# A change to a kernel

A Trainium2 kernel in raw Bass. Each change is traced through the code before it is run; then its result is given, and at the end why.

## The inputs

From the reference program:

~~~python
D_MODEL = 1024
BATCH = 1
SEQ = 512
DEPTH = 1
HEAD_DIM = 64
N_HEADS_SB = 8
N_HEADS_FOX = 8
D_SB = N_HEADS_SB * HEAD_DIM
D_FOX = N_HEADS_FOX * HEAD_DIM
D_FF = 2816
CONV_WIDTH = 3
Q_BLOCK = 128
LN_EPS = 1e-5
DEEPNORM_ALPHA = (2.0 * DEPTH) ** 0.25
DEEPNORM_BETA = (8.0 * DEPTH) ** -0.25
FORGET_BIAS_MEAN = 3.0
SPLIT_SIZES = (D_SB, D_SB, D_SB, D_FOX, D_FOX, D_FOX, N_HEADS_FOX, D_MODEL, D_MODEL)
SPLIT_POINTS = tuple(int(v) for v in np.cumsum(SPLIT_SIZES)[:-1])
N_IN = int(sum(SPLIT_SIZES))
kernel_name = 'hybrid_stickbreak_fox_convglu_deepnorm'
_drawn_inputs = setup_inputs
def setup_inputs(seed: int = 0) -> dict:
    key = jax.random.key(seed)
    ks = jax.random.split(key, 16)
    f32 = jnp.float32
    x = jax.random.normal(ks[0], (BATCH, SEQ, D_MODEL), f32)
    col_scale = np.ones((N_IN,), np.float32)
    bounds = (0,) + SPLIT_POINTS + (N_IN,)
    for idx in (2, 5):
        col_scale[bounds[idx]:bounds[idx + 1]] = DEEPNORM_BETA
    bias_offset = np.zeros((N_IN,), np.float32)
    bias_offset[bounds[6]:bounds[7]] = FORGET_BIAS_MEAN
    w_in = jax.random.normal(ks[1], (DEPTH, D_MODEL, N_IN), f32) * D_MODEL ** -0.5 * jnp.asarray(col_scale)
    b_in = 0.02 * jax.random.normal(ks[2], (DEPTH, N_IN), f32) + jnp.asarray(bias_offset)
    w_proj_sb = jax.random.normal(ks[3], (DEPTH, D_SB, D_MODEL), f32) * D_SB ** -0.5 * DEEPNORM_BETA
    w_proj_fox = jax.random.normal(ks[4], (DEPTH, D_FOX, D_MODEL), f32) * D_FOX ** -0.5 * DEEPNORM_BETA
    w_out = jax.random.normal(ks[5], (DEPTH, D_MODEL, D_MODEL), f32) * D_MODEL ** -0.5 * DEEPNORM_BETA
    ln1_g = 1.0 + 0.02 * jax.random.normal(ks[6], (DEPTH, D_MODEL), f32)
    ln1_b = 0.02 * jax.random.normal(ks[7], (DEPTH, D_MODEL), f32)
    w_up = jax.random.normal(ks[8], (DEPTH, D_MODEL, 2 * D_FF), f32) * D_MODEL ** -0.5
    w_conv = jax.random.normal(ks[9], (DEPTH, CONV_WIDTH, D_FF), f32) * CONV_WIDTH ** -0.5
    b_conv = 0.02 * jax.random.normal(ks[10], (DEPTH, D_FF), f32)
    w_down = jax.random.normal(ks[11], (DEPTH, D_FF, D_MODEL), f32) * D_FF ** -0.5 * DEEPNORM_BETA
    ln2_g = 1.0 + 0.02 * jax.random.normal(ks[12], (DEPTH, D_MODEL), f32)
    ln2_b = 0.02 * jax.random.normal(ks[13], (DEPTH, D_MODEL), f32)
    return {'x': x, 'w_in': w_in, 'b_in': b_in, 'w_proj_sb': w_proj_sb,
            'w_proj_fox': w_proj_fox, 'w_out': w_out, 'ln1_g': ln1_g, 'ln1_b': ln1_b,
            'w_up': w_up, 'w_conv': w_conv, 'b_conv': b_conv, 'w_down': w_down,
            'ln2_g': ln2_g, 'ln2_b': ln2_b}
def setup_inputs(seed=0):
    import zlib
    import numpy as np
    out = dict(_drawn_inputs(seed))
    spreads = {}
    factors = {'ln1_b': 2.741, 'b_conv': 8.0, 'ln2_g': 2.892, 'ln2_b': 2.747}
    for name, (base, spread) in spreads.items():
        noise = np.random.default_rng([zlib.crc32(name.encode()), seed]).standard_normal(out[name].shape)
        drawn = base * np.exp(spread * noise) if base else spread * noise
        out[name] = __import__('jax').numpy.asarray(drawn.astype(out[name].dtype))
    for name, factor in factors.items():
        out[name] = (out[name] * factor).astype(out[name].dtype)
    return out
~~~

## The kernel

This version passes the check below. Parts that the changes do not touch are left out, as marked.

~~~python
import concourse.bass as bass
from concourse import mybir
from contextlib import ExitStack
P = 128
D_MODEL = 1024
SEQ = 512
HEAD_DIM = 64
D_SB = 512
D_FOX = 512
N_FORGET = 8
D_FF = 2816
CONV_WIDTH = 3
LN_EPS = 1e-5
ALPHA = 2.0 ** 0.25
KB = D_MODEL // P
SB = SEQ // P
FB = D_FF // P
# ... lines 18 to 24 left out
def fills_of_halves():
    fills, gate = [], 0
# ... lines 27 to 37 left out
FILLS = fills_of_halves()
# ... lines 39 to 49 left out
        last = fill_banks[-1][-1]
# ... lines 51 to 54 left out
FILL_BANKS, MIXED_BANKS = banks_of_halves()
QK_BLOCK = {(h // 2 + 1, index): FIRST[h] + k for h in range(HALVES) for k, (kind, index) in enumerate(FILLS[h])
            if kind == "qk"}
N_MERGE = FIRST[HALVES]
N_UP = N_MERGE + KB
N_DOWN = N_UP + 2 * FB
# ... lines 61 to 69 stand in the diff
COL_CW = COL_F + 1
COL_CB = COL_CW + CONV_WIDTH * FB
COL_SEL = COL_CB + FB
COL_MASK = COL_SEL + 6
N_COLS = COL_MASK + N_FORGET
# ... lines 75 to 78 left out
def layer(nc, xT, x_tok, w_stream, w_out, cols, rows, square, out):
    f32, f32r, bf16 = mybir.dt.float32, mybir.dt.float32r, mybir.dt.bfloat16
    ACT, ALU, AX = mybir.ActivationFunctionType, mybir.AluOpType, mybir.AxisListType
    ds = bass.ds
    K = 1024
    area_w = (nc.sbuf_base + 63) // 64 * 64
    area_x, area_o, area_g = area_w + 32 * K, area_w + 64 * K, area_w + 96 * K
    area_a, area_c = area_w + 128 * K, area_w + 198 * K
    assert area_c + 5952 + 4 * K <= nc.sbuf_usable_end
    def at(name, shape, dt, offset):
        return nc.alloc_sbuf_tensor_at(name, shape, dt, offset=offset)
    w_raw = at("w_raw", [P, W_SLOTS, 1024], f32, area_w)
    w_lo = at("w_lo", [P, W_SLOTS, 1024], f32r, area_w)
    w_hi = at("w_hi", [P, W_SLOTS, 1024], f32r, area_w + 16 * K)
# ... lines 93 to 143 left out
    wout_lo = at("wout_lo", [P, KB, D_MODEL], f32r, area_a + 32 * K)
    mg_t = at("mg_t", [P, 2, SEQ], f32, area_a + 64 * K)
    warm = at("warm", [P, SEQ], bf16, area_a)
    aT = at("aT", [P, FB, SEQ], f32, area_a)
    conv = at("conv", [P, 2, SEQ], f32, area_a + 44 * K)
    gelu = at("gelu", [P, 2, SEQ], f32, area_a + 48 * K)
    s_at = {m: area_x + 8 * K * (m - 1) for m in range(1, 5)}
# ... lines 151 to 160 stand in the diff
    ident = at("ident", [P, P], f32, area_c + 2048 + 576)
    ident_bf = at("ident_bf", [P, P], bf16, area_c + 2624 + 1536)
    mask_bf = at("mask_bf", [P, 2, P], bf16, area_c + 2624 + 1792)
    sb_mask = at("sb_mask", [P, 2, P], f32, area_c + 2624 + 512)
    fx_mask = at("fx_mask", [P, SEQ], f32, area_g + 26 * K)
    small = area_c + 2624 + 2816
# ... lines 167 to 179 left out
    def plain(ap):
        return ap.bitcast(f32)
    with ExitStack() as ctx:
        ps = ctx.enter_context(nc.psum_tensor("ps", [P, 8 * 512], f32))
# ... lines 184 to 186 left out
        def sem(name):
            return ctx.enter_context(nc.semaphore(name))
        raw_in = [sem(f"raw_in{i}") for i in range(W_SLOTS)]
# ... lines 190 to 198 left out
        hi_ready, lo_ready = sem("hi_ready"), sem("lo_ready")
        wout_hi_done, wout_split = sem("wout_hi_done"), sem("wout_split")
        block_done = sem("block_done")
# ... lines 202 to 230 left out
                                                                sem("ln_halved"), sem("ln_scale"))
        ln_gained, ln_done = sem("ln_gained"), sem("ln_done")
        x1_turned, x1_hi_done, x1_split = sem("x1_turned"), sem("x1_hi_done"), sem("x1_split")
        cv_biased, cv_one, cv_done, gelu_done = sem("cv_biased"), sem("cv_one"), sem("cv_done"), sem("gelu_done")
# ... lines 235 to 241 stand in the diff
        FREE_MERGE = 4
        FREE_ACT = 2
        block = ctx.enter_context(nc.Block())
        def rows_of(e):
            return slice(HEAD_DIM * e, HEAD_DIM * (e + 1))
# ... lines 247 to 251 left out
            r = rows_of(e)
            return (sb_q, sb_k, fx_q)[j][e][r, :] if j < 3 else k_bias_rows[r, e, :]
        def f_columns(tile, half_):
            return tile[:, N_F % 4, :].rearrange("p (k c) -> p k c", c=P)[:, :, HEAD_DIM * half_:HEAD_DIM * (half_ + 1)]
# ... lines 256 to 263 stand in the diff
            return f % W_SLOTS if f < FB - 1 else W_SLOTS
        @block.sync
        def _(sp):
            def load(n, slot):
                sp.dma_start(w_raw[:, slot, :], w_stream[ds(n, 1), :, :].rearrange("o p c -> p (o c)")
                             if not isinstance(n, int) else w_stream[n, :, :]).then_inc(raw_in[slot], 16)
            def load_x(k):
                sp.dma_start(xT_raw[:, k, :], xT[k, :, :]).then_inc(x_in[k], 16)
            sp.dma_start(xT_raw[:, 0, :], xT[0, :, :]).then_inc(x_in[0], 16)
            sp.dma_start(w_raw[:, 0, 0:512], w_stream[0, :, 0:512]).then_inc(first_in, 16)
            sp.dma_start(w_raw[:, 0, 512:1024], w_stream[0, :, 512:1024]).then_inc(raw_in[0], 16)
# ... lines 275 to 279 left out
            sp.dma_start(col[:], cols).then_inc(const_in, 16)
            sp.dma_start(ident[:], square[:, 0, :]).then_inc(const_in, 16)
            sp.dma_start(sq_raw[:], square).then_inc(const_in, 16)
            sp.dma_start(vb_row[:], rows[0, :].partition_broadcast(P)).then_inc(vb_in, 16)
            def load_row(r):
                sp.dma_start(ln_rows[:, r, :], rows[1 + r, :].partition_broadcast(P)).then_inc(row_in[r], 16)
            def load_when_free(n):
                sp.wait_ge(block_done, n - (W_SLOTS - 1))
                load(n, n % W_SLOTS)
            def stack(b):
                for e in range(2):
                    own, other = rows_of(e), other_rows(e)
                    q, k = (sb_q[e], sb_k[e]) if b == 0 else (fx_q[e], fx_k[e])
                    k_other = k_lo[own, :] if b == 0 else k_bias_rows[own, e, :]
                    sp.dma_start(plain(q[other, :]), plain(q[own, :])).then_inc(stack_in[b], 16)
                    sp.dma_start(plain(k[other, :]), plain(k_other)).then_inc(stack_in[b], 16)
            for n in range(W_SLOTS, N_PAIR + 3):
                load_when_free(n)
                if n == N_PAIR + 2:
                    sp.wait_ge(qk_split, 2)
                    stack(0)
            for h in range(HALVES):
                pair = (h + 1) // 2
                for k in range(len(FILLS[h])):
                    load_when_free(FIRST[h] + 3 + k)
                    if h == 0 and k == 0:
                        sp.wait_ge(qk_split, 4)
                        stack(1)
                    if h % 2 == 1 and h < TAIL and k >= 2:
                        sp.wait_ge(qk_split, pair * 4 + 2 * (k - 1))
                        stack(k - 2)
            load_when_free(N_MERGE + 3)
            sp.wait_ge(fx_mixed, HALVES)
            for k in range(KB):
                if k == 3:
                    sp.wait_ge(o_split[0], HALVES)
                    sp.wait_ge(o_split[1], HALVES)
                sp.dma_start(wout_raw[:, k, :], w_out[P * k:P * (k + 1), :]).then_inc(wout_in[k], 16)
                if k % 2 == 1:
                    load_when_free(N_MERGE + 4 + k // 2)
            for s in range(SB):
                load_when_free(N_UP + s)
                sp.wait_ge(merged, FREE_MERGE + 2 * s + 2)
                sp.dma_start(x1[:, s, :], x_tok[P * s:P * (s + 1), :]).then_inc(tok_in[s], 16)
# ... lines 324 to 333 stand in the diff
            for n in range(N_UP + 4 + 4 * n_loop, N_DOWN + 4):
                load_when_free(n)
            for r in range(2, 4):
                load_row(r)
            sp.wait_ge(block_done, N_DOWN)
            for k in range(RESIDENT):
                sp.dma_start(r_raw[:, k, :], w_stream[N_RESIDENT + k, :, :]).then_inc(last_in[k], 16)
            n_loop = (N_RESIDENT - N_DOWN - 4) // 4
            with sp.Fori(0, n_loop) as i:
                for j in range(4):
                    sp.wait_ge(block_done, 4 * i + (N_DOWN + 1 + j))
# ... lines 345 to 347 left out
            for s in range(SB):
                for half_ in range(2):
                    cs = slice(512 * half_, 512 * (half_ + 1))
                    sp.wait_ge(ln_done, 2 * (SB + s) + half_ + 1)
                    sp.dma_start(out[P * s:P * (s + 1), cs], x1[:, s, cs]).then_inc(stored, 16)
            sp.wait_ge(stored, 16 * 2 * SB)
        @block.gpsimd
        def _(pool):
            def low(n, slot):
                pool.wait_ge(hi_ready, n + 1)
                for half_ in range(2):
                    cs = slice(512 * half_, 512 * (half_ + 1))
                    lo = nc.gpsimd.tensor_tensor(w_lo[:, slot, cs], w_raw[:, slot, cs], plain(w_hi[:, slot, cs]),
                                                 ALU.subtract)
                lo.then_inc(lo_ready, 1)
            def v_low(pair):
                for b in range(2):
                    pool.wait_ge(v_hi_done, pair * 2 + (b + 1))
                    nc.gpsimd.tensor_tensor(v_parts[:, b, :, :, 1, :], v_of_pair(pair, b),
                                            plain(v_parts[:, b, :, :, 0, :]), ALU.subtract).then_inc(v_split, 1)
# ... lines 368 to 372 left out
            pool.wait_ge(hi_ready, N_F + 1)
            nc.gpsimd.tensor_tensor(f_columns(w_hi, 1), f_columns(w_raw, 1), plain(f_columns(w_hi, 0)),
                                    ALU.subtract).then_inc(lo_ready, 1)
# ... lines 376 to 385 left out
            with pool.Fori(0, 2) as i:
                for j in range(4):
                    d = 4 * i + j
                    low(4 * i + (N_MERGE + 2 + j), (N_MERGE + 2 + j) % 4)
                    pool.wait_ge(wout_hi_done, d + 1)
                    row_block = (slice(None), ds(d, 1))
                    nc.gpsimd.tensor_tensor(wout_lo[row_block].rearrange("p o c -> p (o c)"),
# ... lines 393 to 429 stand in the diff
                    low(4 * i + (first + j), (first + j) % 4)
            for n in range(first + 4 * n_loop, N_RESIDENT):
                low(n, n % 4)
            for k in range(RESIDENT):
                pool.wait_ge(hi_ready, N_RESIDENT + k + 1)
                nc.gpsimd.tensor_tensor(r_lo[:, k, :], r_raw[:, k, :], plain(r_hi[:, k, :]),
                                        ALU.subtract).then_inc(lo_ready, 1)
        @block.scalar
        def _(act):
# ... lines 439 to 442 left out
            def arrived(n, slot, turn):
                act.wait_ge(raw_in[slot], turn * 16 + 16)
            def high(n, slot, turn, used):
                arrived(n, slot, turn)
                if used is not None:
                    act.wait_ge(block_done, used)
                nc.scalar.activation(w_hi[:, slot, :], w_raw[:, slot, :], ACT.Copy).then_inc(hi_ready, 1)
            def high_in_order(n):
                high(n, n % 4, n // 4, n - 3 if n >= 4 else None)
            table(SET_LN_EXP)
            for k in range(KB):
                act.wait_ge(x_in[k], 16)
                nc.scalar.activation(xT_hi[:, k, :], xT_raw[:, k, :], ACT.Copy).then_inc(xhi_ready, 1)
# ... lines 456 to 459 left out
                nc.scalar.activation(w_hi[:, 0, 512:1024], w_raw[:, 0, 512:1024], ACT.Copy).then_inc(hi_ready, 1)
            arrived(N_F, N_F % 4, N_F // 4)
            act.wait_ge(block_done, N_F - 3)
            nc.scalar.activation(f_columns(w_hi, 0), f_columns(w_raw, 0), ACT.Copy).then_inc(hi_ready, 1)
            for n in range(N_F + 1, N_F + 4):
                high_in_order(n)
            act.wait_ge(block_done, N_F + 1)
            for e in range(2):
                nc.scalar.activation(f_swap[rows_of(e), :], ps[other_rows(e), 0:SEQ], ACT.Copy).then_inc(f_swapped, 1)
# ... lines 469 to 497 left out
            def read_fill(h, k):
                kind, index = FILLS[h][k]
# ... lines 500 to 510 left out
            def half(h):
# ... lines 512 to 554 left out
                for b, mixed in ((1, fx_mixed), (0, sb_mixed)):
                    place = 512 * MIXED_BANKS[h][b]
# ... lines 557 to 573 left out
            for d in range(KB):
                for b in range(2):
                    gate = g_all[:, d + KB * b, :]
                    nc.scalar.activation(gate, gate, ACT.Sigmoid).then_inc(gated, 1)
                high_in_order(N_MERGE + d + 3)
                act.wait_ge(wout_in[d], 16)
                nc.scalar.activation(wout_hi[:, d, :], wout_raw[:, d, :], ACT.Copy).then_inc(wout_hi_done, 1)
# ... lines 581 to 589 left out
            def x1_high(s):
                for half_ in range(2):
                    act.wait_ge(x1_turned, 2 * s + half_ + 1)
                    nc.scalar.activation(x1T_hi[:, 4 * half_:4 * half_ + 4, P * s:P * (s + 1)],
                                         bank(2 * s + half_).rearrange("p (k c) -> p k c", c=P),
                                         ACT.Copy).then_inc(x1_hi_done, 1)
# ... lines 596 to 601 left out
            def a_high(f, slot):
                act.wait_ge(act_ready, f + (FREE_ACT + 1))
                if not isinstance(f, int) or W_SLOTS <= f < FB - 1:
                    act.wait_ge(block_done, f + (N_DOWN - W_SLOTS + 1))
                nc.scalar.activation(a_hi[:, slot, :], aT[:, ds(f, 1), :].rearrange("p o c -> p (o c)"),
                                     ACT.Copy).then_inc(a_hi_done, 1)
            def gate_conv(f, j):
                act.wait_ge(act_ready, f + 1)
                nc.scalar.activation(conv[:, j, :], bank(2 * j), ACT.Identity,
                                     bias=col[:, ds(COL_CB + f, 1)],
                                     scale=col[:, ds(f * CONV_WIDTH + (COL_CW + CONV_WIDTH - 1), 1)]
                                     ).then_inc(cv_biased, 1)
            def gate_gelu(f, j):
                act.wait_ge(cv_done, f + 1)
                nc.scalar.activation(gelu[:, j, :], conv[:, j, :], ACT.Gelu).then_inc(gelu_done, 1)
            def plain_up(f):
                act.wait_ge(block_done, N_UP + 2 * f + 1)
                gate_conv(f, f % 2)
                gate_gelu(f, f % 2)
# ... lines 621 to 664 stand in the diff
            plain_up(0)
            x_sum_high(2)
            high_in_order(N_UP + 5)
            high_in_order(N_UP + 6)
            plain_up(1)
            x_sum_high(3)
            high_in_order(N_UP + 7)
            plain_up(2)
# ... lines 673 to 688 stand in the diff
            plain_up(FB - 2)
            high_in_order(N_DOWN + 1)
            high_in_order(N_DOWN + 2)
            plain_up(FB - 1)
            table(SET_LN_EXP)
# ... lines 694 to 696 left out
            n_loop = (N_RESIDENT - N_DOWN - 5) // 4
# ... lines 698 to 703 left out
            for k in range(RESIDENT):
                act.wait_ge(last_in[k], 16)
                nc.scalar.activation(r_hi[:, k, :], r_raw[:, k, :], ACT.Copy).then_inc(hi_ready, 1)
# ... lines 707 to 711 left out
        def _(dve):
# ... lines 713 to 716 left out
            nc.vector.tensor_copy(w_hi[:, 0, 0:512], w_raw[:, 0, 0:512]).then_inc(first_hi, 1)
# ... lines 718 to 768 left out
            def split_qk(j, m, read):
                dve.wait_ge(block_read, read)
                whole = qk_t[:, j % 2, :]
                halves = [(rows_of(e), e) for e in range(2)]
# ... lines 773 to 822 left out
            def half(h):
# ... lines 824 to 853 left out
                for b in (1, 0):
                    place = 512 * MIXED_BANKS[h][b]
# ... lines 856 to 887 left out
            def ln_add(s, k, half_, bank_):
                part = half_of(s, half_)
# ... lines 890 to 894 left out
            def ln_norm(s, k, gain):
# ... lines 896 to 898 left out
                nc.vector.tensor_scalar(ln_var[:], bn_mv[:, 1:2], LN_EPS, None, ALU.add).then_inc(ln_vared, 1)
                if s == 0:
                    dve.wait_ge(row_in[gain], 16)
                nc.vector.scalar_tensor_tensor(x1[:, s, :], x1[:, s, :], bn_mv[:, 0:1], ln_rows[:, gain, :],
                                               ALU.subtract, ALU.mult).then_inc(ln_gained, 1)
                dve.wait_ge(ln_vared, k + 1)
                dve.wait_ge(ln_rooted, k + 1)
                nc.vector.scalar_tensor_tensor(ln_nt[:], ln_r0[:], ln_r0[:], ln_var[:], ALU.mult,
                                               ALU.mult).then_inc(ln_newton, 1)
                dve.wait_ge(ln_newton, k + 1)
                nc.vector.tensor_scalar(ln_nt[:], ln_nt[:], -0.5, 1.5, ALU.mult, ALU.add).then_inc(ln_halved, 1)
                dve.wait_ge(ln_halved, k + 1)
                nc.vector.tensor_tensor(ln_r[:], ln_nt[:], ln_r0[:], ALU.mult).then_inc(ln_scale, 1)
# ... lines 912 to 915 left out
                for half_ in range(2):
                    part = half_of(s, half_)
                    nc.vector.scalar_tensor_tensor(part, part, ln_r[:],
                                                   ln_rows[:, gain + 1, 512 * half_:512 * (half_ + 1)],
                                                   ALU.mult, ALU.add).then_inc(ln_done, 1)
# ... lines 921 to 935 left out
            dve.sem_inc(act_ready, FREE_ACT)
            def taps(f, j):
                for t, (before, after) in ((1, (cv_biased, cv_one)), (2, (cv_one, cv_done))):
                    dve.wait_ge(before, f + 1)
                    nc.vector.scalar_tensor_tensor(
                        conv[:, j, t:SEQ], ps[:, 512 * 2 * j:512 * (2 * j + 1) - t],
                        col[:, ds(f * CONV_WIDTH + (COL_CW + CONV_WIDTH - 1 - t), 1)], conv[:, j, t:SEQ],
                        ALU.mult, ALU.add).then_inc(after, 1)
            def times_up(f, j, ready, count):
                dve.wait_ge(gelu_done, f + 1)
# ... lines 946 to 959 stand in the diff
            def blocks(ap):
                return ap.rearrange("p k (s c) -> p k s c", c=P)
            def turned(keys):
                banks = ps[:, 4 * 512:8 * 512].rearrange("p (s b k c) -> p b k s c", s=2, b=2, c=P)
                return banks[:, keys, :, :, :]
            def x_sum(m):
                hi = lambda keys, tokens=0: blocks(plain(x_quarter(x1T_hi, keys, tokens)))
# ... lines 967 to 975 left out
                    if done is s_summed:
                        dve.wait_ge(s_part, m)
                    nc.vector.tensor_tensor(whole, a, b, op).then_inc(done, 1)
            def x_sum_low(m):
# ... lines 980 to 1014 stand in the diff
                         a_hi[:, slot, :]).then_inc(a_split, 1)
            dve.wait_ge(x1_split, 2 * SB)
            x_sum(1)
            x_sum(2)
            taps(0, 0)
            x_sum_low(1)
            times_up(0, 0, block_done, N_UP + 2)
            x_sum(3)
            plain_up(1)
            x_sum(4)
            x_sum_low(2)
            taps(2, 0)
# ... lines 1027 to 1038 stand in the diff
            plain_up(FB - 1)
            n_loop = (FB - 3) // 4
            with dve.Fori(0, n_loop) as i:
                for j in range(4):
                    a_low(4 * i + (j + 2), (j + 2) % 4)
            for f in range(2 + 4 * n_loop, FB):
# ... lines 1045 to 1050 left out
        def _(pe):
# ... lines 1052 to 1057 left out
            def weight_ready(n):
                pe.wait_ge(lo_ready, n + 1)
            def column_block(n, slot, bank_, ks=range(KB)):
# ... lines 1061 to 1065 left out
                if KB - 1 in ks:
                    last.then_inc(block_done, 1)
# ... lines 1068 to 1113 left out
            def half(h):
# ... lines 1115 to 1172 left out
                for b, split, hi, lo, mixed in ((1, fx_w_split, fx_hi, fx_lo, fx_mixed),
                                                (0, sb_w_split, sb_hi, sb_lo, sb_mixed)):
                    place = 512 * MIXED_BANKS[h][b]
# ... lines 1176 to 1188 left out
            with pe.Fori(0, 2) as i:
                for j in range(4):
# ... lines 1191 to 1200 left out
                    last.then_inc(block_done, 1)
# ... lines 1202 to 1227 left out
            def up(n, slot, bank_, start, end):
                weight_ready(n)
                for k in range(KB):
                    w = (slice(None), slot, slice(P * k, P * (k + 1)))
                    last = split_product(bank(bank_)[:, start:end], w_hi[w], w_lo[w], x1T_hi[:, k, start:end],
                                         x1T_lo[:, k, start:end], k == 0 and start == 0, k == KB - 1)
                if end == SEQ:
                    last.then_inc(block_done, 1)
            most = SEQ // 2
            pe.wait_ge(x1_split, SB)
            up(N_UP, N_UP % 4, 0, 0, most)
            up(N_UP + 1, (N_UP + 1) % 4, 1, 0, most)
            turn(SB - 1)
            up(N_UP + 2, (N_UP + 2) % 4, 2, 0, most)
            pe.wait_ge(x1_split, 2 * SB)
# ... lines 1243 to 1254 stand in the diff
                        last = split_product(out_, w_high[:, c], w_low[:, c], x_high[:, k, :], x_low[:, k, :],
                                             start and k == 0, False)
# ... lines 1257 to 1294 stand in the diff
                return split_product(bank(DOWN_BANKS[s][half_]), a_hi[as_], a_lo[as_], w_part_hi[ws], w_part_lo[ws],
                                     isinstance(f, int) and f == 0, isinstance(f, int) and f == FB - 1)
            for tokens in ((0, 1), (2, 3)):
                for f in range(2):
                    pe.wait_ge(a_split, f + 1)
                    weight_ready(f + N_DOWN)
                    for s in tokens:
                        if s >= 2:
                            pe.wait_ge(act_ready, FREE_ACT + FB - 3 + s)
                        for half_ in range(2):
                            last = down(s, half_, f, f, w_hi, w_lo, (N_DOWN + f) % 4)
                    if s == SB - 1:
                        last.then_inc(block_done, 1)
            def down_block(f, place):
# ... lines 1309 to 1313 left out
                last.then_inc(block_done, 1)
            n_loop = (FB - RESIDENT - 2) // 4
# ... lines 1316 to 1332 left out
def kernel(x, w_in, b_in, w_proj_sb, w_proj_fox, w_out, ln1_g, ln1_b, w_up, w_conv, b_conv, w_down, ln2_g, ln2_b):
# ... lines 1334 to 1340 left out
    q_sb, k_sb, v_sb, q_fx, k_fx, v_fx, f0, g0 = (0, 512, 1024, 1536, 2048, 2560, 3072, 3072 + N_FORGET)
# ... lines 1342 to 1348 left out
    gate = lambda g: columns(w_in, g0 + P * g)
# ... lines 1350 to 1385 left out
~~~

## The check

Each version is built for the chip and then run in the instruction-level simulator with its race detector on. The run must end, and the outputs must be finite and agree with the reference within bounds. A version can fail by a data race, a semaphore race, a deadlock, NaN or inf, wrong values, a read of memory that it has not written, or a refusal by the build. The simulator fills memory that was never written with NaN and refuses most reads of bytes that still belong to an earlier tile.

## Change 1, to the kernel above

~~~diff
--- before.py
+++ after.py
@@ -61,9 +61,14 @@
 N_BLOCKS = N_DOWN + FB
 W_SLOTS = 4
 RESIDENT = 5
-S_FROM, S_END = 2, FB // 2 - 1
-N_S = S_END - S_FROM
+S_FIRST, S_LAST, ROUND = 5, 19, 4
+ROUNDS = (S_LAST - S_FIRST + 2) // ROUND
 SUMS = (1, 2, 4, 3)
+def by_seven(f):
+    return S_FIRST <= f <= S_LAST and (f - S_FIRST) % ROUND < ROUND - 1
+def sevens_ahead(f):
+    return sum(map(by_seven, range(f)))
+N_S = sevens_ahead(FB)
 COL_QK = 0
 COL_G = COL_QK + 4 * PAIRS
 COL_F = COL_G + NG
@@ -151,10 +156,11 @@
     s_raw = {m: at(f"s_raw{m}", [P, KB // 2, SEQ // 2], f32, s_at[m]) for m in s_at}
     s_lo = {m: at(f"s_lo{m}", [P, KB // 2, SEQ // 2], f32r, s_at[m]) for m in s_at}
     s_hi = {m: at(f"s_hi{m}", [P, KB // 2, SEQ // 2], f32r, s_at[m] + 4 * K) for m in s_at}
-    t_raw = {m: at(f"t_raw{m}", [P, 512], f32, area_a + (50 + 2 * m) * K) for m in range(1, 5)}
+    t_raw = {m: at(f"t_raw{m}", [P, 512], f32, area_g + (14 + 2 * m) * K) for m in range(1, 5)}
     t_lo = {m: at(f"t_lo{m}", [P, 512], f32r, area_a + (50 + 2 * m) * K) for m in range(1, 5)}
     t_hi = {m: at(f"t_hi{m}", [P, 512], f32r, area_a + (58 + 2 * m) * K) for m in range(1, 5)}
     b11_lo = at("b11_lo", [P, 512], f32r, area_a + 68 * K)
+    b21_lo = at("b21_lo", [P, 512], f32r, area_c)
     p_copy = at("p_copy", [P, 4, SEQ // 2], f32, area_c + 5952)
     f_lhs = at("f_lhs", [P, SEQ], f32, area_c)
     col = at("col", [P, N_COLS], f32, area_c + 2048)
@@ -235,7 +241,7 @@
         act_ready, a_hi_done, a_split = sem("act_ready"), sem("a_hi_done"), sem("a_split")
         s_part, s_summed, s_hi_done, s_split = sem("s_part"), sem("s_summed"), sem("s_hi_done"), sem("s_split")
         t_summed, t_hi_done, t_split = sem("t_summed"), sem("t_hi_done"), sem("t_split")
-        p_done, p_copied, b21_lo = sem("p_done"), sem("p_copied"), sem("b21_lo")
+        p_done, p_copied, b21_split = sem("p_done"), sem("p_copied"), sem("b21_split")
         up_right, up_left, gate_left, gate_done = sem("up_right"), sem("up_left"), sem("gate_left"), sem("gate_done")
         STACK = 4 * 16
         N_RESIDENT = N_BLOCKS - RESIDENT
@@ -256,8 +262,18 @@
         def v_of_pair(pair, b):
             return v_all[:, :, ds(pair * P + D_SB * b, P)].rearrange("p s (e d) -> p s e d", e=2)
         HALF = SEQ // 2
-        GATE_SLOT, UP_SLOT = (N_UP + 2) % 4, (N_UP + 3) % 4
-        C11, C21, C12, C22 = (ps[:, c:c + HALF] for c in (1024, 1024 + HALF, 3 * 512, 5 * 512))
+        def block_of(f0, i):
+            return 8 * i + (N_UP + 2 * f0)
+        def count_of(f0, i, each, k=0):
+            return 3 * each * i + (each * sevens_ahead(f0) + k)
+        def slot_of(f0, g):
+            return (N_UP + 2 * f0 + g) % 4
+        def turn_of(f0, i, g):
+            return 2 * i + (N_UP + 2 * f0 + g) // 4
+        def quarters_of(f0):
+            j = f0 % 2
+            starts = 1024 * j, 1024 * j + HALF, 1024 * j + 512, (4 + j) * 512
+            return (ps[:, c:c + HALF] for c in starts)
         def x_quarter(tile, keys, tokens):
             return tile[:, 4 * keys:4 * keys + 4, HALF * tokens:HALF * (tokens + 1)]
         def a_slot(f):
@@ -324,10 +340,7 @@
                 if s < 2:
                     load_row(s)
             n_loop = (N_DOWN + 3 - N_UP - 4) // 4
-            assert n_loop == S_END
-            for n in range(N_UP + 4, N_UP + 4 + 4 * S_FROM):
-                load_when_free(n)
-            with sp.Fori(S_FROM, S_END) as i:
+            with sp.Fori(0, n_loop) as i:
                 for j in range(4):
                     sp.wait_ge(block_done, 4 * i + (N_UP + 1 + j))
                     load(4 * i + (N_UP + 4 + j), (N_UP + j) % 4)
@@ -393,37 +406,42 @@
                                             wout_raw[row_block].rearrange("p o c -> p (o c)"),
                                             plain(wout_hi[row_block].rearrange("p o c -> p (o c)")),
                                             ALU.subtract).then_inc(wout_split, 1)
-            for n in range(N_UP + 2, N_UP + 4 * S_FROM + 2):
-                low(n, n % 4)
-            def sum_low(i, m):
-                pool.wait_ge(t_hi_done, 4 * i + (SUMS.index(m) + 1 - 4 * S_FROM))
-                if m in (1, 2):
-                    pool.wait_ge(t_summed, 4 * i + (m + 1))
+            def sum_low(f0, i, m):
+                pool.wait_ge(t_hi_done, count_of(f0, i, 4, m))
                 nc.gpsimd.tensor_tensor(t_lo[m][:], t_raw[m][:], plain(t_hi[m][:]),
                                         ALU.subtract).then_inc(t_split, 1)
-            def quarters_low(i):
-                pool.wait_ge(hi_ready, 4 * i + (N_UP + 3))
-                nc.gpsimd.tensor_tensor(b11_lo[:], w_raw[:, GATE_SLOT, 0:512],
-                                        plain(w_hi[:, GATE_SLOT, 0:512]), ALU.subtract).then_inc(lo_ready, 1)
-                pool.wait_ge(hi_ready, 4 * i + (N_UP + 4))
-                nc.gpsimd.tensor_tensor(w_hi[:, UP_SLOT, 0:512], w_raw[:, UP_SLOT, 512:1024],
-                                        plain(w_hi[:, UP_SLOT, 512:1024]), ALU.subtract).then_inc(lo_ready, 1)
-            def up_low(i, more):
-                sum_low(i, 1)
-                pool.wait_ge(t_summed, 4 * i + 3)
-                nc.gpsimd.tensor_tensor(w_lo[:, GATE_SLOT, 512:1024], w_raw[:, GATE_SLOT, 512:1024],
-                                        plain(w_hi[:, GATE_SLOT, 512:1024]), ALU.subtract).then_inc(b21_lo, 1)
-                for m in (2, 3, 4):
-                    sum_low(i, m)
-                for j in range(4, 6):
-                    low(4 * i + (N_UP + j), (N_UP + j) % 4)
-                if more:
-                    quarters_low(i + 1)
-            quarters_low(S_FROM)
-            with pool.Fori(S_FROM, S_END - 1) as i:
-                up_low(i, True)
-            up_low(S_END - 1, False)
-            first = N_UP + 4 * S_END + 2
+            def seven_low(g0, i):
+                gate, up = slot_of(g0, 0), slot_of(g0, 1)
+                pool.wait_ge(hi_ready, block_of(g0, i) + 1)
+                if by_seven(g0 - 1):
+                    pool.wait_ge(block_done, block_of(g0 - 1, i) + 1)
+                nc.gpsimd.tensor_tensor(b11_lo[:], w_raw[:, gate, 0:512], plain(w_hi[:, gate, 0:512]),
+                                        ALU.subtract).then_inc(lo_ready, 1)
+                pool.wait_ge(hi_ready, block_of(g0, i) + 2)
+                nc.gpsimd.tensor_tensor(w_hi[:, up, 0:512], w_raw[:, up, 512:1024], plain(w_hi[:, up, 512:1024]),
+                                        ALU.subtract).then_inc(lo_ready, 1)
+                sum_low(g0, i, 1)
+                nc.gpsimd.tensor_tensor(b21_lo[:], w_raw[:, gate, 512:1024], plain(w_hi[:, gate, 512:1024]),
+                                        ALU.subtract).then_inc(b21_split, 1)
+                sum_low(g0, i, 2)
+            def up_low(f0, i):
+                if by_seven(f0):
+                    sum_low(f0, i, 3)
+                    sum_low(f0, i, 4)
+                if by_seven(f0 + 1):
+                    seven_low(f0 + 1, i)
+                else:
+                    for g in range(2):
+                        low(block_of(f0 + 1, i) + g, slot_of(f0 + 1, g))
+            pool.sem_inc(t_split, 4)
+            for f in range(S_FIRST):
+                up_low(f, 0)
+            with pool.Fori(0, ROUNDS - 1) as i:
+                for f in range(S_FIRST, S_FIRST + ROUND):
+                    up_low(f, i)
+            for f in range(S_FIRST, S_FIRST + ROUND):
+                up_low(f, ROUNDS - 1)
+            first = N_UP + 2 * S_LAST + 6
             n_loop = (N_RESIDENT - first) // 4
             with pool.Fori(0, n_loop) as i:
                 for j in range(4):
@@ -621,44 +639,45 @@
             def x_sum_high(m):
                 act.wait_ge(s_summed, m)
                 nc.scalar.activation(s_hi[m][:], s_raw[m][:], ACT.Copy).then_inc(s_hi_done, 1)
-            def w_sum_high(i, m):
-                act.wait_ge(t_summed, 4 * i + (SUMS.index(m) + 1))
+            def w_sum_high(f0, i, m):
+                act.wait_ge(t_summed, count_of(f0, i, 4, SUMS.index(m) + 1))
+                act.wait_ge(p_done, count_of(f0, i, 5, (1, 3, 4, 5)[m - 1]))
                 nc.scalar.activation(t_hi[m][:], t_raw[m][:], ACT.Copy).then_inc(t_hi_done, 1)
-            def gate_high(i):
-                arrived(None, GATE_SLOT, i + (N_UP + 2) // 4)
-                act.wait_ge(block_done, 4 * i + (N_UP - 1))
-                nc.scalar.activation(w_hi[:, GATE_SLOT, :], w_raw[:, GATE_SLOT, :], ACT.Copy).then_inc(hi_ready, 1)
-            def up_quarter_high(i):
-                arrived(None, UP_SLOT, i + (N_UP + 3) // 4)
-                act.wait_ge(block_done, 4 * i + N_UP)
-                nc.scalar.activation(w_hi[:, UP_SLOT, 512:1024], w_raw[:, UP_SLOT, 512:1024],
-                                     ACT.Copy).then_inc(hi_ready, 1)
-            def next_high(i, j):
-                n = N_UP + j
-                high(None, n % 4, i + n // 4, 4 * i + (n - 3))
-            def copy(i, k, place):
-                act.wait_ge(p_done, 5 * i + (k + 1 - 5 * S_FROM))
+            def next_high(f0, i, g):
+                slot = slot_of(f0, g)
+                own = slice(512, 1024) if g == 1 and by_seven(f0) else slice(0, 1024)
+                arrived(None, slot, turn_of(f0, i, g))
+                act.wait_ge(block_done, block_of(f0, i) + (g - 3))
+                nc.scalar.activation(w_hi[:, slot, own], w_raw[:, slot, own], ACT.Copy).then_inc(hi_ready, 1)
+            def copy(f0, i, k, place):
+                act.wait_ge(p_done, count_of(f0, i, 5, 6 + k))
                 nc.scalar.activation(p_copy[:, k, :], place, ACT.Copy).then_inc(p_copied, 1)
-            def up_high(i, more):
-                for m in SUMS[1:]:
-                    w_sum_high(i, m)
-                act.wait_ge(block_done, 4 * i + (N_UP + 1))
-                gate_conv(2 * i, 0)
-                copy(i, 0, C12)
-                next_high(i, 4)
-                copy(i, 1, C22)
-                gate_gelu(2 * i, 0)
-                next_high(i, 5)
-                copy(i, 2, C22)
-                copy(i, 3, C22)
-                if more:
-                    gate_high(i + 1)
-                act.wait_ge(gate_done, i + (1 - S_FROM))
-                gate_conv(2 * i + 1, 1)
-                if more:
-                    up_quarter_high(i + 1)
-                    w_sum_high(i + 1, 1)
-                gate_gelu(2 * i + 1, 1)
+            def up_high(f0, i):
+                before, now, after = map(by_seven, (f0 - 1, f0, f0 + 1))
+                c11, c21, c12, c22 = quarters_of(f0)
+                last = 4 * i + (f0 - 1)
+                if now:
+                    w_sum_high(f0, i, 4)
+                if before:
+                    act.wait_ge(gate_done, count_of(f0 - 1, i, 1, 1))
+                else:
+                    act.wait_ge(block_done, block_of(f0 - 1, i) + 1)
+                gate_conv(last, (f0 - 1) % 2)
+                if now:
+                    copy(f0, i, 0, c12)
+                    copy(f0, i, 1, c22)
+                gate_gelu(last, (f0 - 1) % 2)
+                next_high(f0 + 1, i, 0)
+                if now:
+                    copy(f0, i, 2, c22)
+                next_high(f0 + 1, i, 1)
+                if after:
+                    w_sum_high(f0 + 1, i, 1)
+                    w_sum_high(f0 + 1, i, 2)
+                if now:
+                    copy(f0, i, 3, c22)
+                if after:
+                    w_sum_high(f0 + 1, i, 3)
             high_in_order(N_UP + 3)
             x_sum_high(1)
             high_in_order(N_UP + 4)
@@ -673,16 +692,13 @@
             x_sum_high(4)
             high_in_order(N_UP + 8)
             high_in_order(N_UP + 9)
-            plain_up(3)
-            gate_high(S_FROM)
-            up_quarter_high(S_FROM)
-            w_sum_high(S_FROM, 1)
-            with act.Fori(S_FROM, S_END - 1) as i:
-                up_high(i, True)
-            up_high(S_END - 1, False)
-            high_in_order(N_DOWN - 2)
-            high_in_order(N_DOWN - 1)
-            act.wait_ge(p_done, 5 * N_S)
+            up_high(S_FIRST - 1, 0)
+            with act.Fori(0, ROUNDS - 1) as i:
+                for f in range(S_FIRST, S_FIRST + ROUND):
+                    up_high(f, i)
+            for f in range(S_FIRST, S_FIRST + ROUND):
+                up_high(f, ROUNDS - 1)
+            act.wait_ge(p_done, 5 * N_S + 5)
             a_high(0, 0)
             a_high(1, 1)
             high_in_order(N_DOWN)
@@ -946,14 +962,15 @@
                 dve.wait_ge(ready, count)
                 nc.vector.tensor_tensor(aT[:, ds(f, 1), :].rearrange("p o c -> p (o c)"), bank(2 * j + 1),
                                         gelu[:, j, :], ALU.mult).then_inc(act_ready, 1)
-            def times_halves(f, count):
+            def times_halves(f, j, count):
                 dve.wait_ge(gelu_done, f + 1)
-                dve.wait_ge(up_left, count)
-                dve.wait_ge(up_right, count)
-                halves = ps[:, 3 * 512:7 * 512].rearrange("p (t c) -> p t c", t=2)[:, :, 0:HALF]
-                nc.vector.tensor_tensor(aT[:, ds(f, 1), :].rearrange("p o (t c) -> p (o t) c", t=2), halves,
-                                        gelu[:, 1, :].rearrange("p (t c) -> p t c", t=2),
-                                        ALU.mult).then_inc(act_ready, 1)
+                _, _, c12, c22 = quarters_of(j)
+                for t, ready, part in ((0, up_left, c12), (1, up_right, c22)):
+                    dve.wait_ge(ready, count)
+                    cs = slice(HALF * t, HALF * (t + 1))
+                    half_done = nc.vector.tensor_tensor(aT[:, ds(f, 1), cs].rearrange("p o c -> p (o c)"), part,
+                                                        gelu[:, j, cs], ALU.mult)
+                half_done.then_inc(act_ready, 1)
             def plain_up(f):
                 taps(f, f % 2)
                 times_up(f, f % 2, block_done, N_UP + 2 * f + 2)
@@ -980,35 +997,47 @@
                 dve.wait_ge(s_hi_done, m)
                 dve.wait_ge(s_summed, m)
                 split_lo(s_lo[m][:], s_raw[m][:], s_hi[m][:]).then_inc(s_split, 1)
-            def w_sum(i, m):
-                b11, b21 = (w_raw[:, GATE_SLOT, 512 * k:512 * (k + 1)] for k in range(2))
-                b12, b22 = (w_raw[:, UP_SLOT, 512 * k:512 * (k + 1)] for k in range(2))
+            def w_sum(f0, i, m):
+                gate, up = slot_of(f0, 0), slot_of(f0, 1)
+                b11, b21 = (w_raw[:, gate, 512 * k:512 * (k + 1)] for k in range(2))
+                b12, b22 = (w_raw[:, up, 512 * k:512 * (k + 1)] for k in range(2))
                 a, b = {1: (b12, b11), 2: (b22, t_raw[1][:]), 4: (b21, t_raw[2][:]), 3: (b22, b12)}[m]
                 if m == 1:
-                    for slot in (GATE_SLOT, UP_SLOT):
-                        dve.wait_ge(raw_in[slot], 16 * i + (16 * ((N_UP + 2 + (slot == UP_SLOT)) // 4) + 16))
+                    for g in range(2):
+                        dve.wait_ge(raw_in[slot_of(f0, g)], 16 * turn_of(f0, i, g) + 16)
                 else:
-                    dve.wait_ge(t_summed, 4 * i + SUMS.index(m))
+                    dve.wait_ge(t_summed, count_of(f0, i, 4, SUMS.index(m)))
+                dve.wait_ge(t_split, count_of(f0, i, 4, m))
                 nc.vector.tensor_tensor(t_raw[m][:], a, b, ALU.subtract).then_inc(t_summed, 1)
-            def up_products(i, more):
-                count = i + (1 - S_FROM)
-                for m in SUMS[1:]:
-                    w_sum(i, m)
-                taps(2 * i, 0)
-                times_up(2 * i, 0, block_done, 4 * i + (N_UP + 2))
-                dve.wait_ge(p_copied, 4 * i + (3 - 4 * S_FROM))
-                dve.wait_ge(block_done, 4 * i + (N_UP + 4))
-                nc.vector.tensor_tensor(C12, C12, p_copy[:, 2, :], ALU.add).then_inc(up_left, 1)
-                dve.wait_ge(p_copied, 4 * i + (4 - 4 * S_FROM))
-                nc.vector.tensor_tensor(C22, C22, p_copy[:, 0, :], ALU.add).then_inc(up_right, 1)
-                dve.wait_ge(p_done, 5 * i + (5 - 5 * S_FROM))
-                nc.vector.tensor_tensor(C11, C11, p_copy[:, 1, :], ALU.add).then_inc(gate_left, 1)
-                dve.wait_ge(gate_left, count)
-                nc.vector.tensor_tensor(C21, C21, p_copy[:, 3, :], ALU.add).then_inc(gate_done, 1)
-                if more:
-                    w_sum(i + 1, 1)
-                taps(2 * i + 1, 1)
-                times_halves(2 * i + 1, count)
+            def up_products(f0, i):
+                before, now, after = map(by_seven, (f0 - 1, f0, f0 + 1))
+                last, j = 4 * i + (f0 - 1), (f0 - 1) % 2
+                if before:
+                    c11, c21, _, _ = quarters_of(f0 - 1)
+                    dve.wait_ge(p_done, count_of(f0 - 1, i, 5, 10))
+                    nc.vector.tensor_tensor(c11, c11, p_copy[:, 1, :], ALU.add).then_inc(gate_left, 1)
+                    dve.wait_ge(gate_left, count_of(f0 - 1, i, 1, 1))
+                    nc.vector.tensor_tensor(c21, c21, p_copy[:, 3, :], ALU.add).then_inc(gate_done, 1)
+                taps(last, j)
+                if after:
+                    w_sum(f0 + 1, i, 1)
+                if before:
+                    times_halves(last, j, count_of(f0 - 1, i, 1, 1))
+                else:
+                    times_up(last, j, block_done, block_of(f0 - 1, i) + 2)
+                if after:
+                    w_sum(f0 + 1, i, 2)
+                    w_sum(f0 + 1, i, 4)
+                _, _, c12, c22 = quarters_of(f0)
+                if now:
+                    dve.wait_ge(p_copied, count_of(f0, i, 4, 3))
+                    dve.wait_ge(block_done, block_of(f0, i) + 2)
+                    nc.vector.tensor_tensor(c12, c12, p_copy[:, 2, :], ALU.add).then_inc(up_left, 1)
+                if after:
+                    w_sum(f0 + 1, i, 3)
+                if now:
+                    dve.wait_ge(p_copied, count_of(f0, i, 4, 4))
+                    nc.vector.tensor_tensor(c22, c22, p_copy[:, 0, :], ALU.add).then_inc(up_right, 1)
             def a_low(f, slot):
                 dve.wait_ge(a_hi_done, f + 1)
                 split_lo(a_lo[:, slot, :], aT[:, ds(f, 1), :].rearrange("p o c -> p (o c)"),
@@ -1027,12 +1056,12 @@
             x_sum_low(3)
             times_up(2, 0, block_done, N_UP + 6)
             x_sum_low(4)
-            plain_up(3)
-            dve.sem_inc(t_summed, 4 * S_FROM)
-            w_sum(S_FROM, 1)
-            with dve.Fori(S_FROM, S_END - 1) as i:
-                up_products(i, True)
-            up_products(S_END - 1, False)
+            up_products(S_FIRST - 1, 0)
+            with dve.Fori(0, ROUNDS - 1) as i:
+                for f in range(S_FIRST, S_FIRST + ROUND):
+                    up_products(f, i)
+            for f in range(S_FIRST, S_FIRST + ROUND):
+                up_products(f, ROUNDS - 1)
             a_low(0, 0)
             a_low(1, 1)
             plain_up(FB - 2)
@@ -1243,12 +1272,11 @@
             for n in range(N_UP, N_UP + 3):
                 up(n, n % 4, n - N_UP, most, SEQ)
             up(N_UP + 3, (N_UP + 3) % 4, 3, 0, SEQ)
-            def plain_up(f, j):
-                pe.wait_ge(act_ready, f + 1)
+            def plain_up(f0, i=0):
+                pe.wait_ge(act_ready, 4 * i + (f0 + 1))
                 for g in range(2):
-                    m = 2 * j + g
-                    up(2 * f + (N_UP + g), (N_UP + m) % 4, m, 0, SEQ)
-            def seven_products(i):
+                    up(block_of(f0, i) + g, slot_of(f0, g), 2 * (f0 % 2) + g, 0, SEQ)
+            def seven_products(f0, i):
                 def times(out_, w_high, w_low, x_high, x_low, start=False):
                     for k in range(KB // 2):
                         c = slice(P * k, P * (k + 1))
@@ -1257,38 +1285,46 @@
                     return last
                 def x_parts(keys, tokens):
                     return x_quarter(x1T_hi, keys, tokens), x_quarter(x1T_lo, keys, tokens)
-                def sum_ready(k):
-                    pe.wait_ge(t_split, 4 * i + (k - 4 * S_FROM))
+                def sum_ready(m):
+                    pe.wait_ge(t_split, count_of(f0, i, 4, m + 4))
                 def copied(k):
-                    pe.wait_ge(p_copied, 4 * i + (k - 4 * S_FROM))
-                pe.wait_ge(act_ready, 2 * i + 2)
+                    pe.wait_ge(p_copied, count_of(f0, i, 4, k))
+                c11, c21, c12, c22 = quarters_of(f0)
+                gate, up_ = slot_of(f0, 0), slot_of(f0, 1)
+                pe.wait_ge(act_ready, 4 * i + (f0 + 1))
                 pe.wait_ge(s_split, 4)
                 sum_ready(1)
-                times(C12, t_hi[1], t_lo[1], s_hi[1], s_lo[1], True).then_inc(p_done, 1)
-                weight_ready(4 * i + (N_UP + 2))
-                times(C22, w_hi[:, GATE_SLOT, 0:512], b11_lo, *x_parts(0, 0), True).then_inc(p_done, 1)
-                pe.wait_ge(b21_lo, i + (1 - S_FROM))
-                times(C11, w_hi[:, GATE_SLOT, 512:1024], w_lo[:, GATE_SLOT, 512:1024], *x_parts(1, 0),
-                      True).then_inc(block_done, 1)
+                times(c12, t_hi[1], t_lo[1], s_hi[1], s_lo[1], True).then_inc(p_done, 1)
+                weight_ready(block_of(f0, i))
+                times(c22, w_hi[:, gate, 0:512], b11_lo, *x_parts(0, 0), True).then_inc(p_done, 1)
+                pe.wait_ge(b21_split, count_of(f0, i, 1, 1))
+                pe.wait_ge(t_summed, count_of(f0, i, 4, 3))
+                times(c11, w_hi[:, gate, 512:1024], b21_lo, *x_parts(1, 0), True).then_inc(block_done, 1)
                 sum_ready(2)
                 copied(2)
-                times(C22, t_hi[2], t_lo[2], s_hi[2], s_lo[2]).then_inc(p_done, 1)
-                weight_ready(4 * i + (N_UP + 3))
-                pe.wait_ge(t_summed, 4 * i + 4)
-                times(C12, w_hi[:, UP_SLOT, 512:1024], w_hi[:, UP_SLOT, 0:512], s_hi[4], s_lo[4]
-                      ).then_inc(block_done, 1)
+                times(c22, t_hi[2], t_lo[2], s_hi[2], s_lo[2]).then_inc(p_done, 1)
+                weight_ready(block_of(f0, i) + 1)
+                pe.wait_ge(t_summed, count_of(f0, i, 4, 4))
+                times(c12, w_hi[:, up_, 512:1024], w_hi[:, up_, 0:512], s_hi[4], s_lo[4]).then_inc(block_done, 1)
                 sum_ready(3)
                 copied(3)
-                times(C22, t_hi[3], t_lo[3], s_hi[3], s_lo[3]).then_inc(p_done, 1)
+                times(c22, t_hi[3], t_lo[3], s_hi[3], s_lo[3]).then_inc(p_done, 1)
                 sum_ready(4)
-                times(C21, t_hi[4], t_lo[4], *x_parts(1, 1)).then_inc(p_done, 1)
-            for f in range(2, 2 * S_FROM):
-                plain_up(f, f % 2)
-            with pe.Fori(S_FROM, S_END) as i:
-                plain_up(2 * i, 0)
-                seven_products(i)
-            for f in range(FB - 2, FB):
-                plain_up(f, f % 2)
+                times(c21, t_hi[4], t_lo[4], *x_parts(1, 1)).then_inc(p_done, 1)
+            def round_(i):
+                for f in range(S_FIRST, S_FIRST + ROUND):
+                    if by_seven(f):
+                        seven_products(f, i)
+                    else:
+                        plain_up(f, i)
+            for f in range(2, S_FIRST):
+                plain_up(f)
+            pe.sem_inc(p_done, 5)
+            with pe.Fori(0, ROUNDS - 1) as i:
+                round_(i)
+            round_(ROUNDS - 1)
+            for f in range(S_FIRST + ROUND * ROUNDS, FB):
+                plain_up(f)
             def down(s, half_, f, slot_a, w_part_hi, w_part_lo, slot_w):
                 as_ = (slice(None), slot_a, slice(P * s, P * (s + 1)))
                 ws = (slice(None), slot_w, slice(512 * half_, 512 * (half_ + 1)))
~~~

### Trace

1. Hunks in order.
 - Constants become S_FIRST=5, S_LAST=19, ROUND=4, ROUNDS=16//4=4, with `by_seven` and `sevens_ahead`.
 - `t_raw` moves to area_g+16K..24K. Tile `b21_lo` appears at area_c, and semaphore `b21_lo` becomes `b21_split`.
 - Helpers give block, count, slot, turn and PSUM quarters.
 - SP: one loop loads the up blocks.
 - Pool: `seven_low` and `up_low`, plus `sem_inc(t_split, 4)`.
 - ACT: `next_high`, `copy` and `up_high` over f0.
 - DVE: `times_halves` splits in two, and `w_sum` and `up_products` go by f0.
 - PE: `seven_products(f0, i)`, `round_`, and `sem_inc(p_done, 5)`.

2. Sets. With FB=22, `by_seven` holds for 5,6,7, 9,10,11, 13,14,15, 17,18,19, so N_S=12. PE rounds cover f=5..8, 9..12, 13..16 and 17..20. `range(S_FIRST + ROUND * ROUNDS, FB)` leaves f=21, which is plain. f=8, 12, 16 and 20 are plain as well.

3. Memory. `t_raw` ends at area_g+24K, below `fx_mask` at 26K. `t_lo` lies at area_a+52K..60K, `t_hi` at 60K..68K and `b11_lo` at 68K..70K; `conv` and `gelu` end at 52K. `b21_lo` is 2048 bytes over `f_lhs` and stops at `col`. Other tenants of area_g and area_c are in lines left out. The Pool operands are all SBUF, as they must be.

4. Do the sum counts match? Let s be the number of earlier sevens.
 - `w_sum` waits `t_split` 4s+m. With the base of 4 that is the previous seven's m-th split, so the `t_raw[m]` reuse is ordered.
 - DVE issues m=1,2,4,3, and `SUMS.index` gives 0,1,2,3.
 - ACT makes `t_hi` in order 1,2,3,4, and Pool waits 4s+m.
 - PE's `sum_ready(m)` is 4s+m+4.
 - `t_hi` reuse waits `p_done` 5s+(1,3,4,5). Those are the products reading t1, t2, t3 and t4, shifted by the base of 5. For f=5 the waits 1, 3, 4 and 5 are met by the seed. These agree.

5. PSUM for f=5 (j=1): c11 and c21 share bank 2, c12 is bank 3, c22 is bank 5. For f=6 they are banks 0, 1 and 4. Does x_sum still read banks 4..7? `pe.wait_ge(s_split, 4)` follows every `s_summed`, so it does not. c21 has no start flag, but c11's first matmul clears the bank's bits and the columns are disjoint, so c21 overwrites. This is the first idiom in the Trainium skill's page "PSUM — Partial Sum Buffer". Bank reuse waits `act_ready` f+1, which is f-2 finished: its count is f-2+3.

6. Copies: `copy` k waits `p_done` 5s+6+k, i.e. product k+1. `copied(2)` precedes t2 into c22 and also covers c12's copy. `copied(3)` precedes t3. DVE adds to c12 after block_done of the up block and adds to c11 only after `p_done` 5s+10, when c21 is complete. `p_copy` is rewritten after `gate_done` of the preceding seven, which comes after `up_right` in DVE order. No two engines meet in a bank here.

7. `b11_lo` and `b21_lo` reuse: for f=6 Pool waits block_done of f=5's gate block. For f=9 it waits hi_ready of its gate block, and ACT had waited `block_of - 3`, which is f=7's c11 complete. Both close.

8. Weight slots in a real seven: SP reloads the gate slot after c11's block_done. PE waited `b21_split` and `t_summed` 4s+3 first, so DVE's reads for m=1,2,4 and Pool's reads are over. For the up slot PE waited `t_summed` 4s+4. These two added waits are what protect w_raw, so any trip that prepares a seven without PE running one loses them.

9. Last trip. Helpers run `for f in range(S_FIRST, S_FIRST + ROUND)` with ROUNDS-1=3. At f0=8 the real f is 20, and `after` is `by_seven(f0 + 1)` = `by_seven(9)`, which is True. The real next index is 12+9=21, which is not a seven, but the bound S_LAST is tested on f0 and never sees i. On i=0..2 the answer is right (f=9, 13, 17); on i=3 it is wrong.

10. Consequences for blocks N_UP+42 and N_UP+43 (f=21). ACT: `next_high(9, 3, 1)` copies only columns 512:1024 of the up slot. Pool: `seven_low(9, 3)` leaves w_raw unsplit and puts the low part of B22 in `w_hi[:, up, 0:512]`. PE runs the plain `up`, reading `w_hi` and `w_lo` in full. `w_lo` is the same bytes as `w_raw`, still the raw weights, so the gate product gets roughly hi+raw, about double. The up product uses low parts of other columns as high parts. aT row block 21 is finite and wrong.

11. Does it hang instead? The extra `t_split` waits are 49..52, and the twelve sevens give 4+48=52. The extra `p_done` waits are 61..65, and the total is 65. Extra `t_summed` values 49..52 come from DVE. Pool gets `t_hi_done` 49 and 50. lo_ready gets its two increments, and `first` = N_UP+44 = N_DOWN continues. Everything is met, so nothing hangs.

12. Are the extra reads ordered against reloads? SP loads N_UP+46 into the gate slot of block N_UP+42 after `block_done` N_UP+43. PE raises that after `act_ready` 22 and `lo_ready` N_UP+43 only.
 - In `up_products(8, 3)`, DVE's act_ready 22 comes from `times_halves(19)`. `w_sum(9,3,2)`, `w_sum(9,3,4)` and `w_sum(9,3,3)` come after it.
 - `w_sum` m=4 reads `b21` in w_raw of the gate slot. Nothing that PE or SP waits for follows it: the waits `t_summed` 51 and 52 exist only in `seven_products`.
 - Pool reads the same half for `b21_lo` after its lo_ready increments, and plain `up` has no `b21_split` wait.
 - SP's load N_UP+47 likewise meets `w_sum` m=3 in the up slot, since block_done N_UP+44 needs no `t_summed`.
 So DMA writes and DVE/Pool reads of w_raw are unordered. Durations probably keep them apart, but no semaphore does.

13. Remaining places: `times_halves` reads one PSUM tensor and one SBUF tensor per instruction, which is legal. Its second half completes last on VectorE's in-order queue, so its `act_ready` covers both. `a_low(0,0)` follows on DVE, and ACT's `a_high` follows `p_done` 65.

14. Weighing: the cause is `by_seven(9)` at i=3. It produces two faults. One is an unordered reload of w_raw against DVE's and Pool's extra reads, met during the run by the race detector. The other is wrong values in f=21, certain but seen only when outputs are compared. The missing order holds on every schedule, and the reload is reached before the comparison. The forecast is a data race, with wrong values as the close alternative should the detector judge by actual timing.

Verdict before the run: it fails with a data race (chance of passing: 3 in 100).

### Result

The version read memory that it had not written, or went out of bounds.

~~~text
RuntimeError: Attempt to read data for sbuf tensor w_lo_50 (id: 7) accessed memory that's potentially conflicting with
  - w_raw_49 (line 94, 
~~~

## Trying a fix

Steps 9 and 10 found it: `w_lo_50` is the `w_lo` that plain `up` reads for f=21, and `w_raw_49` still owns its bytes. The message is cut after line 94. Pool, ACT and DVE need true indices in the peeled round; PE's helpers never look ahead.

~~~diff
--- before.py
+++ after.py
@@ -440,6 +440,6 @@
                 for f in range(S_FIRST, S_FIRST + ROUND):
                     up_low(f, i)
-            for f in range(S_FIRST, S_FIRST + ROUND):
-                up_low(f, ROUNDS - 1)
+            for f in range(S_FIRST + ROUND * (ROUNDS - 1), S_FIRST + ROUND * ROUNDS):
+                up_low(f, 0)
             first = N_UP + 2 * S_LAST + 6
             n_loop = (N_RESIDENT - first) // 4
@@ -697,6 +697,6 @@
                 for f in range(S_FIRST, S_FIRST + ROUND):
                     up_high(f, i)
-            for f in range(S_FIRST, S_FIRST + ROUND):
-                up_high(f, ROUNDS - 1)
+            for f in range(S_FIRST + ROUND * (ROUNDS - 1), S_FIRST + ROUND * ROUNDS):
+                up_high(f, 0)
             act.wait_ge(p_done, 5 * N_S + 5)
             a_high(0, 0)
@@ -1061,6 +1061,6 @@
                 for f in range(S_FIRST, S_FIRST + ROUND):
                     up_products(f, i)
-            for f in range(S_FIRST, S_FIRST + ROUND):
-                up_products(f, ROUNDS - 1)
+            for f in range(S_FIRST + ROUND * (ROUNDS - 1), S_FIRST + ROUND * ROUNDS):
+                up_products(f, 0)
             a_low(0, 0)
             a_low(1, 1)
~~~

The peeled round becomes f0=17..20 with i=0. `by_seven(21)` is False, so Pool calls `low`, ACT copies whole slots and DVE makes no extra sums. Counts stay equal: `sevens_ahead(17)` is 9, as three rounds of three; the block shift of 24 keeps slots and moves turns by 6. Sum totals become 52 for `t_split` and 48 for `t_summed`. The remaining risk is a race or an overlap in left-out lines that this fault hid. Chance of passing: 86 in 100.

The patched version passed the check.

The run confirms the three peeled loops: with f0=17..20 and i=0 the check passes, while all other code, PE's included, stays the same; no run tested a hunk alone, and the patched version was not run on a chip. The patch cures the fault: block 21 gets `low` and whole-width copies. It adds no wait and gives up no part of the change. The printed code shows no further place to mend.

## Why change 1 failed

The deciding rule comes from the check: most reads of bytes that still belong to an earlier tile are refused. `w_raw` and `w_lo` both start at `area_w`, so a plain block may be read only after Pool's `low` has rewritten its slot.

Before the change, `up_low` ran `low` for the next plain block's pair on every trip, and its flag `more`, False for `S_END - 1`, stopped the preparation of a further seven.

A chip would be harmed by the code's own arithmetic: raw weights enter as low parts, and `w_hi[:, up, 0:512]` holds low parts of other columns (not run).

The trace in hindsight. Step 14 went wrong. Step 10 had closed with "finite and wrong", assuming that the simulator would carry the raw bytes through. The check states that most such reads are refused, and the message shows this one refused, which makes this read the failure.

Step 14 then put the reload race first. Step 12's own numbers contradict that: the load of N_UP+46 waits `block_done` N_UP+43, which PE raises only after its gate matmuls have read `w_lo`. The refused read comes before that reload on every schedule.

Step 12's race stands by the code, though no run reported it. It is incomplete, since `w_sum` m=2 also reads the up slot after `act_ready` 22. Its sentence that the waits `t_summed` 51 and 52 exist only in `seven_products` is false: DVE's `w_sum(9, 3, 3)` waits 51 and ACT's `w_sum_high(9, 3, 3)` waits 52, but neither PE's plain `up` nor these reloads wait for them.

Step 8 speaks of two added waits, but it names three, and the change adds only `t_summed` 4s+3: the `b21_split` wait was there as `b21_lo`, and `t_summed` was already awaited before the up block's product. That the waits protect `w_raw` stands.

Step 11's extra `p_done` waits are 61, 63 and 64, not 61..65: the offsets are `(1, 3, 4, 5)[m - 1]`, and `w_sum_high` for m=4 is not run for f=21. Its finding that nothing hangs is unaffected. The patched version has neither the extra sums nor the extra `seven_low`, so it lacks that race.

To carry over. When a loop is peeled by passing a first-round index plus a trip number, check that every predicate on the next index sees the real index in the last round. If a producer is skipped while its semaphore still rises, look for a read through an aliased tile name and date it against any later race.
